# A change to a kernel

A Trainium2 kernel in Tile. Each change is traced through the code before it is run; then its result is given, and at the end why.

## The inputs

From the reference program:

~~~python
D_MODEL = 1024
BATCH = 1
SEQ = 128
DEPTH = 2
DEC_BATCH = 1
DEC_SEQ = 1024
PAST_LEN = 128
GRID_W = 64
Q_BLOCK = 128
D_MIX = D_MODEL
DIFF_HEADS = 4
DIFF_HEAD_DIM = 32
DIFF_V_DIM = 2 * DIFF_HEAD_DIM
DIFF_W = DIFF_HEADS * DIFF_V_DIM
S5_CH = 16
S5_W = D_MIX // 4
S5_GROUPS = S5_W // S5_CH
S5_STATE = 64
MLA_HEADS = 8
MLA_NOPE = 64
MLA_ROPE = 32
MLA_V = 64
MLA_Q_RANK = D_MODEL // 4
MLA_KV_RANK = D_MODEL // 8
MLA_W = MLA_HEADS * MLA_V
FFN_HIDDEN = ((8 * D_MODEL + 3 * 256 - 1) // (3 * 256)) * 256
IN_SIZES = (DIFF_HEADS * 2 * DIFF_HEAD_DIM, DIFF_HEADS * 2 * DIFF_HEAD_DIM, DIFF_W,
            S5_W, MLA_Q_RANK, MLA_KV_RANK, MLA_ROPE)
IN_W = sum(IN_SIZES)
IN_OFFSETS = tuple(sum(IN_SIZES[:i + 1]) for i in range(len(IN_SIZES) - 1))
ALPHA = (2 * DEPTH) ** 0.25
BETA = (8 * DEPTH) ** -0.25
LN_EPS = 1e-5
RMS_EPS = 1e-6
ROPE_BASE = 10000.0
kernel_name = "hybrid_diff_s5_mla_prefix_dit_step"
F32 = jnp.float32
~~~

The reference program's inputs, by name, type and shape:

~~~text
x_prompt: float32 [1, 128, 1024]
x_sample: float32 [1, 1024, 1024]
c: float32 [1, 1024]
cache_diff_k: float32 [1, 2, 128, 4, 64]
cache_diff_v: float32 [1, 2, 128, 4, 64]
cache_mla_ckv: float32 [1, 2, 128, 128]
cache_mla_krope: float32 [1, 2, 128, 32]
state_s5: float32 [1, 2, 2, 16, 64, 2]
c_ctx: float32 [1024]
w_ada: float32 [2, 1024, 6144]
b_ada: float32 [2, 6144]
w_in: float32 [2, 1024, 1440]
w_out: float32 [2, 1024, 1024]
diff_lq1: float32 [2, 32]
diff_lk1: float32 [2, 32]
diff_lq2: float32 [2, 32]
diff_lk2: float32 [2, 32]
diff_norm_g: float32 [2, 64]
s5_lam_re: float32 [2, 2, 16, 64]
s5_lam_im: float32 [2, 2, 16, 64]
s5_log_dt: float32 [2, 2, 16]
s5_b_re: float32 [2, 2, 16, 64, 16]
s5_b_im: float32 [2, 2, 16, 64, 16]
s5_c_re: float32 [2, 2, 16, 16, 64]
s5_c_im: float32 [2, 2, 16, 16, 64]
s5_d: float32 [2, 16, 16]
s5_w_glu: float32 [2, 256, 256]
mla_q_norm_g: float32 [2, 256]
mla_w_uq: float32 [2, 256, 768]
mla_kv_norm_g: float32 [2, 128]
mla_w_uk: float32 [2, 128, 512]
mla_w_uv: float32 [2, 128, 512]
ln1_g: float32 [2, 1024]
ln1_b: float32 [2, 1024]
ln2_g: float32 [2, 1024]
ln2_b: float32 [2, 1024]
ffn_w_gate: float32 [2, 1024, 2816]
ffn_w_up: float32 [2, 1024, 2816]
ffn_w_down: float32 [2, 2816, 1024]
~~~

## The kernel

This version passes the check below. Parts that the changes do not touch are left out, as marked.

~~~python
import math
from contextlib import ExitStack
import numpy as np
import concourse.bass as bass
import concourse.tile as tile
from concourse import mybir
from concourse._compat import with_exitstack
F32 = mybir.dt.float32
F32R = mybir.dt.float32r
I32 = mybir.dt.int32
AF = mybir.ActivationFunctionType
OP = mybir.AluOpType
AX = mybir.AxisListType
PSUM = bass.MemoryType.PSUM
DRAM = bass.MemoryType.DRAM
L = 2
D = 1024
KD = D // 128
NS = 1024
NP = 128
N = NS + NP
NT = N // 128
CH = 384
NCH = N // CH
SPLIT = NS - 2 * CH
PAST = 128
NK = NS + PAST
NKALL = NK + NP
H_DIFF = 4
H_MLA = 8
G = 16
NCS = NS // 8
NCP = NP // 8
NC_ = NCS + NCP
FT = 22
PARTS = [(0, 4), (4, 8), (8, 12), (12, 16), (16, 19), (19, 22)]
ALPHA = (2 * L) ** 0.25
EPS_LN = 1e-5 / (ALPHA * ALPHA)
EPS_RMS = 1e-6
MAGIC = 12582912.0
TWO_PI = 2.0 * math.pi
SC_D = 32 ** -0.5
SC_M = 96 ** -0.5
def _split3(v):
    hi = np.float32(v)
    hi = (hi.view(np.uint32) & np.uint32(0xFFFFF000)).view(np.float32)
    r = v - float(hi)
    mid = (np.float32(r).view(np.uint32) & np.uint32(0xFFFFF000)).view(np.float32)
    return float(hi), float(mid), float(np.float32(r - float(mid)))
@with_exitstack
def dit_step(ctx, tc, ins, outs):
    nc = tc.nc
    vec, act, pool, pe, sp = nc.vector, nc.scalar, nc.gpsimd, nc.tensor, nc.sync
    def open_pool(name, space=None, side=None):
        kw = dict(name=name, bufs=1, reuse_waits="tile")
        if space is not None:
            kw["space"] = space
        if side is not None:
            kw["side"] = side
        g = tc.tile_pool(**kw)
        return g, g.__enter__()
    def close(g):
        g.__exit__(None, None, None)
    def dma(out, in_):
        return sp.dma_start(out, in_)
    def raw(ap):
        return ap.bitcast(F32)
    def split(hi, lo, src, eng, hi_eng=None):
        if hi_eng is None:
            act.copy(hi, src)
        else:
            hi_eng.tensor_copy(hi, src)
        eng.tensor_tensor(lo, src, raw(hi), op=OP.subtract)
    def mm3(ps, wh, wl, xh, xl, first, last):
        pe.matmul(ps, wh, xh, start=first, stop=False)
        pe.matmul(ps, wh, xl, start=False, stop=False)
        pe.matmul(ps, wl, xh, start=False, stop=last)
    uid = [0]
    def T(p, shape, dt, tag, bufs=1):
        uid[0] += 1
        return p.tile(shape, dt, tag=tag, bufs=bufs, name=f"{tag}_{uid[0]}")
    _, con = open_pool("con", side="right")
    ctx.callback(close, _)
    gW, W = open_pool("W", side="right")
    ctx.callback(close, gW)
    gD, dr = open_pool("dr", space=DRAM)
    ctx.callback(close, gD)
    ident = T(con, [128, 128], F32, "ident")
    dma(ident, ins["ident"])
    onec = T(con, [128, 2], F32, "onec")
    vec.memset(onec, 1.0)
    lnp = T(con, [128, 4, L, KD], F32, "lnp")
    dma(lnp, ins["lnp"])
    bada = T(con, [128, L, 48], F32, "bada")
    dma(bada, ins["bada"])
    mods = [T(con, [128, 48, 2], F32, f"mods{l}") for l in range(L)]
    lams = T(con, [128, L], F32, "lams")
    def rsqrt(p, v, n, tag):
        s = T(p, [128, n], I32, tag + "s", 2)
        vec.tensor_scalar(s, v.bitcast(I32), 1, None, op0=OP.logical_shift_right)
        y = T(p, [128, n], F32, tag + "y", 2)
        vec.tensor_scalar(y.bitcast(I32), s, -1.0, float(0x5F3759DF), op0=OP.mult, op1=OP.add)
        a = T(p, [128, n], F32, tag + "a", 2)
        for _ in range(3):
            vec.tensor_tensor(a, y, y, op=OP.mult)
            vec.scalar_tensor_tensor(a, a, -0.5, v, op0=OP.mult, op1=OP.mult)
            vec.scalar_tensor_tensor(y, a, 1.5, y, op0=OP.add, op1=OP.mult)
        return y
    def exp_exact(p, out, x, n, tag):
        xc = T(p, [128, n], F32, tag + "c")
        vec.tensor_scalar(xc, x, -87.0, 88.0, op0=OP.max, op1=OP.min)
        k = T(p, [128, n], F32, tag + "k")
        vec.tensor_scalar(k, xc, 1.0 / math.log(2.0), MAGIC, op0=OP.mult, op1=OP.add)
        vec.tensor_scalar(k, k, -MAGIC, None, op0=OP.add)
        c1, c2, c3 = _split3(math.log(2.0))
        r = T(p, [128, n], F32, tag + "r")
        vec.scalar_tensor_tensor(r, k, -c1, xc, op0=OP.mult, op1=OP.add)
        vec.scalar_tensor_tensor(r, k, -c2, r, op0=OP.mult, op1=OP.add)
        vec.scalar_tensor_tensor(r, k, -c3, r, op0=OP.mult, op1=OP.add)
        e = T(p, [128, n], I32, tag + "e")
        vec.tensor_scalar(e, k, 127.0, 8388608.0, op0=OP.add, op1=OP.mult)
        q = T(p, [128, n], F32, tag + "q")
        vec.tensor_scalar(q, r, 1.0 / math.factorial(8), None, op0=OP.mult)
        for j in range(7, 0, -1):
            vec.scalar_tensor_tensor(q, q, 1.0 / math.factorial(j), r, op0=OP.add, op1=OP.mult)
        vec.scalar_tensor_tensor(out, q, 1.0, e.bitcast(F32), op0=OP.add, op1=OP.mult)
    XS = [T(dr, [KD, 128, N], F32, f"xs{l}") for l in range(L)]
    MX = [T(dr, [KD, 128, N], F32, f"mx{l}") for l in range(L)]
    QD = [T(dr, [2, 256, N], F32, f"qd{l}") for l in range(L)]
    KDR = [T(dr, [2, 256, NKALL], F32, f"kd{l}") for l in range(L)]
    KRD = [T(dr, [2, 32, NKALL], F32, f"krd{l}") for l in range(L)]
    UD = [T(dr, [G, 16, 8, NC_], F32, f"ud{l}") for l in range(L)]
    YD = [T(dr, [G, 16, 8, NC_], F32, f"yd{l}") for l in range(L)]
    BAT = [T(dr, [2, G, 128, 192], F32, f"bat{l}") for l in range(L)]
    WMD = [T(dr, [2, 128, G, 2, 128], F32, f"wmd{l}") for l in range(L)]
    KCD = [T(dr, [16, 15, 256], F32, f"kcd{l}") for l in range(L)]
    TBL = [T(dr, [2, 64, G, 2, 145], F32, f"tbl{l}") for l in range(L)]
    R8D = [T(dr, [2, 128, G], F32, f"r8d{l}") for l in range(L)]
    cond = T(con, [128, KD, 2], F32, "cond")
    dma(cond, ins["cond"])
    act.activation(cond, cond, AF.Silu)
    gA, ada = open_pool("ada", side="right")
    def ada_block(l, blk, eng):
        accs = [T(ada, [128, 512], F32, f"aa{c}") for c in range(2)]
        for k in range(KD):
            w = T(ada, [128, 512], F32, "aw", 2)
            dma(w, ins["w_ada"][l, k * 128:(k + 1) * 128, blk * 512:(blk + 1) * 512])
            for c in range(2):
                sc = cond[:, k, c:c + 1]
                if k == 0:
                    eng.tensor_scalar(accs[c], w, sc, None, op0=OP.mult)
                elif eng is vec:
                    vec.scalar_tensor_tensor(accs[c], w, sc, accs[c], op0=OP.mult, op1=OP.add)
                else:
                    t = T(ada, [128, 512], F32, "at")
                    eng.tensor_scalar(t, w, sc, None, op0=OP.mult)
                    eng.tensor_tensor(accs[c], accs[c], t, op=OP.add)
        return accs
    def ada_sum(l, blk, accs, ps):
        for c in range(2):
            for j in range(4):
                pe.matmul(ps[:, 2 * j + c:2 * j + c + 1], accs[c][:, j * 128:(j + 1) * 128], onec[:, 0:1],
                          start=True, stop=True)
        for c in range(2):
            vec.tensor_tensor(mods[l][:, blk * 4:blk * 4 + 4, c],
                              ps[:, 0:8].rearrange("p (j c) -> p j c", c=2)[:, :, c],
                              bada[:, l, blk * 4:blk * 4 + 4], op=OP.add)
        m = blk // 2
        if m in (1, 4):
            sl = mods[l][:, blk * 4:blk * 4 + 4, :]
            vec.tensor_scalar(sl, sl, 1.0, None, op0=OP.add)
        elif m in (2, 5):
            sl = mods[l][:, blk * 4:blk * 4 + 4, :]
            vec.tensor_scalar(sl, sl, 1.0 / ALPHA, None, op0=OP.mult)
    def cond_ranges(ch):
        if ch < NCH - 1:
            return [(0, CH, 0)]
        return [(0, SPLIT, 0), (SPLIT, CH, 1)]
    def make_h(l, which, ch, k, src, Hp):
        sh, sc = (0, 8) if which == 0 else (24, 32)
        h = T(Hp, [128, CH], F32, "hf", 2)
        for a, b, c in cond_ranges(ch):
            vec.tensor_scalar(h[:, a:b], src[:, a:b], mods[l][:, sc + k, c:c + 1], mods[l][:, sh + k, c:c + 1],
                              op0=OP.mult, op1=OP.add)
        hi = T(Hp, [128, CH], F32R, "hh", 24)
        lo = T(Hp, [128, CH], F32R, "hl", 24)
        split(hi, lo, h, pool)
        return hi, lo
    def load_w(src, kn, lo_eng=None):
        r = T(W, [128, 1024], F32, "wr", 3)[:, :kn * 128]
        dma(r, src)
        h = T(W, [128, 1024], F32R, "wh", 2)[:, :kn * 128]
        lo = T(W, [128, 1024], F32R, "wl", 2)[:, :kn * 128]
        split(h, lo, r, lo_eng or vec)
        return ([h[:, k * 128:(k + 1) * 128] for k in range(kn)],
                [lo[:, k * 128:(k + 1) * 128] for k in range(kn)])
    def linear(ps, w, xh, xl):
        kn = len(w[0])
        for k in range(kn):
            mm3(ps, w[0][k], w[1][k], xh[k], xl[k], k == 0, k == kn - 1)
    gP, pm = open_pool("pm", PSUM)
    gH, Hp = open_pool("H", side="left")
    gAcc, Ap = open_pool("acc", side="left")
    acc = [[T(Ap, [128, CH], F32, "acc", 24) for k in range(KD)] for ch in range(NCH)]
    mps = T(pm, [128, 8, 8], F32, "mm", 4)
    for half in range(2):
        p2 = [T(pm, [2, 512], F32, "ln", 4) for _ in range(2)]
        for k in range(KD):
            w = T(W, [128, 1024], F32, "wr", 3)
            dma(w, ins["w_ada"][0, k * 128:(k + 1) * 128, half * 1024:(half + 1) * 1024])
            for j in range(2):
                pe.matmul(p2[j], cond[:, k, :], w[:, j * 512:(j + 1) * 512], start=k == 0, stop=k == KD - 1)
        row = T(Ap, [2, 1024], F32, "row", 2)
        for j in range(2):
            act.copy(row[:, j * 512:(j + 1) * 512], p2[j])
        for j in range(8):
            mb = T(pm, [128, 2], F32, "mm", 4)
            pe.transpose(mb, row[:, j * 128:(j + 1) * 128], ident[:2, :2])
            i = half * 8 + j
            if half == 0:
                vec.tensor_scalar(mods[0][:, i, :], mb, bada[:, 0, i:i + 1], None, op0=OP.add)
            else:
                vec.tensor_scalar(mods[0][:, i, :], mb, bada[:, 0, i:i + 1], 1.0, op0=OP.add, op1=OP.add)
    H = [[None] * KD for _ in range(NCH)]
    for ch in range(NCH):
# ... lines 226 to 230 left out
        for k in range(KD):
            ps = T(pm, [128, CH], F32, "mm", 4)
            for t in range(3):
                pe.transpose(ps[:, t * 128:(t + 1) * 128], toks[t][:, k * 128:(k + 1) * 128], ident)
            act.copy(acc[ch][k], ps)
            dma(XS[0][k, :, ch * CH:(ch + 1) * CH], acc[ch][k])
            H[ch][k] = make_h(0, 0, ch, k, acc[ch][k], Hp)
    close(gAcc)
    for l in range(L):
        gZ, Z = open_pool("z1", side="left")
        _s5_prep(tc, dict(T=T, dma=dma, Z=Z, pm=pm, ins=ins, l=l, ident=ident, exp_exact=exp_exact,
                             BAT=BAT[l], WMD=WMD[l], KCD=KCD[l], TBL=TBL[l], R8D=R8D[l]))
# ... lines 243 to 247 left out
        vec.tensor_reduce(ls, lp, op=OP.add, axis=AX.X)
        le = T(Z, [128, 2], F32, "le")
        exp_exact(Z, le, ls, 2, "lx")
        lam_init = 0.8 - 0.6 * math.exp(-0.3 * l)
        vec.tensor_tensor(lams[:, l:l + 1], le[:, 0:1], le[:, 1:2], op=OP.subtract)
        vec.tensor_scalar(lams[:, l:l + 1], lams[:, l:l + 1], lam_init, None, op0=OP.add)
        for m in range(6):
# ... lines 255 to 257 left out
            for ch in range(NCH):
                ps = T(pm, [128, CH], F32, "mm", 4)
                linear(ps, w, [H[ch][k][0] for k in range(KD)], [H[ch][k][1] for k in range(KD)])
                if m < 2:
                    act.copy(us[:, :, ch * 48:(ch + 1) * 48].rearrange("p s c -> p c s"),
                             ps.rearrange("p (c s) -> p c s", s=8))
                    continue
                x = T(Z, [128, CH], F32, "rx", 2)
                act.copy(x, ps)
                tb = T(Z, [128, 2, CH], F32, "rt", 2)
                dma(tb, ins["rope_d"][:, :, ch * CH:(ch + 1) * CH])
# ... lines 269 to 330 left out
        for half, (c0, cn) in enumerate(((0, 384), (384, 288))):
# ... lines 332 to 339 left out
            for t in range(NT):
# ... lines 341 to 349 left out
                if half == 0:
                    act.copy(vd[:, kt, :], ps[:, 0:256])
                    vec.tensor_copy(kv[:, t, :], ps[:, 256:384])
                    act.activation(junk[:, 0:128], ps[:, 256:384], AF.Square, accum_out=ssk[:, t:t + 1])
                else:
                    vec.tensor_copy(ql[:, t, :], ps[:, 0:256])
                    act.activation(junk, ps[:, 0:256], AF.Square, accum_out=ssq[:, t:t + 1])
                    act.copy(krx[:, t, :], ps[:, 256:288])
        dma(outs["new_diff_v"][l], vd[:, 9, :])
        vec.tensor_scalar(ssk, ssk, 1.0 / 128, EPS_RMS, op0=OP.mult, op1=OP.add)
# ... lines 360 to 377 left out
        vec.tensor_tensor(t2, x2, tk[:, 1], op=OP.mult)
        vec.tensor_tensor(krp[:, 0:8, 64:80], t1, t2, op=OP.subtract)
        t3 = T(Z, [128, 8, 16], F32, "t3")
        t4 = T(Z, [128, 8, 16], F32, "t4")
        vec.tensor_tensor(t3, x2, tk[:, 0], op=OP.mult)
        vec.tensor_tensor(t4, x1, tk[:, 1], op=OP.mult)
        vec.tensor_tensor(krp[:, 0:8, 80:96], t3, t4, op=OP.add)
        vec.tensor_copy(krp[:, 8, 64:96], krx[:, 8, :])
        dma(outs["new_mla_krope"][l], krx[:, 8, :])
# ... lines 387 to 414 left out
        def scores(q_ap, k_ap, nk, passes):
            s = T(pa, [128, 3, 512], F32, "s", 2)
            cn = min(nk, 384)
            for c in range(nk // cn):
                for i, (a, b) in enumerate(passes):
                    pe.matmul(s[:, c, :cn], q_ap[a], k_ap[b][:, c * cn:(c + 1) * cn], start=i == 0,
                              stop=i == len(passes) - 1)
            return s[:, 0:nk // cn, 0:cn], nk // cn, cn
        def softmax_exp(p, sv, ncn, cn, scale, tag):
            m = T(p, [128, 1], F32, tag + "m", 2)
            vec.tensor_reduce(m, sv, op=OP.max, axis=AX.XY)
            nb = T(p, [128, 1], F32, tag + "nb", 2)
            vec.tensor_scalar(nb, m, -scale, None, op0=OP.mult)
            e = T(p, [128, NK], F32, tag + "e", 2)
            sm = T(p, [128, 1], F32, tag + "l", 2)
            act.activation(e[:, :ncn * cn].rearrange("p (a b) -> p a b", a=ncn), sv, AF.Exp, bias=nb, scale=scale,
                           accum_out=sm)
            return e, sm
        def diff_tile(h, i, qs, ks):
# ... lines 434 to 446 left out
            pool.tensor_scalar(e1[:, :nk], e1[:, :nk], w, None, op0=OP.mult)
            pool.tensor_tensor(e0[:, :nk], e0[:, :nk], e1[:, :nk], op=OP.subtract)
            nkt = nk // 128
            o = T(pa, [128, 512], F32, "t", 2)[:, 0:64]
            kts = list(range(nkt)) if smp else [9]
            for t0 in range(0, nkt, 4):
                n = min(4, nkt - t0)
                pt = T(pa, [128, 512], F32, "t", 2)
                for j in range(n):
                    pe.transpose(pt[:, j * 128:(j + 1) * 128], e0[:, (t0 + j) * 128:(t0 + j + 1) * 128], ident)
                aT = T(X, [128, 512], F32, "aT", 3)
                act.copy(aT[:, :n * 128], pt[:, :n * 128])
                for j in range(n):
                    pe.matmul(o, aT[:, j * 128:(j + 1) * 128], vd[:, kts[t0 + j], h * 64:(h + 1) * 64],
                              start=t0 + j == 0, stop=t0 + j == nkt - 1)
            act.activation(otok[:, i, h * 64:(h + 1) * 64], o, AF.Copy, scale=r0)
        for h in range(H_DIFF):
            qs, ks = [], []
# ... lines 465 to 476 left out
        _s5_core(tc, dict(T=T, dma=dma, X=X, pa=pa, ins=ins, outs=outs, l=l, UD=UD[l], YD=YD[l], BAT=BAT[l],
                          WMD=WMD[l], KCD=KCD[l], TBL=TBL[l], R8D=R8D[l]))
# ... lines 479 to 484 left out
        vec.tensor_reduce(so, sq, op=OP.add, axis=AX.X)
# ... lines 486 to 505 left out
        for ch in range(NCH):
            ge, gh, gl = [], [], []
            for k in range(2):
                yt = T(X, [128, 8, 48], F32, "yt", 2)
                dma(yt, YD[l].rearrange("g n t c -> (g n) t c")[k * 128:(k + 1) * 128, :, ch * 48:(ch + 1) * 48])
                y = T(X, [128, CH], F32, "yg", 4)
                act.activation(y.rearrange("p (c t) -> p c t", t=8), yt[:, ::-1, :].rearrange("p t c -> p c t"),
                               AF.Gelu_apprx_tanh)
                a = T(X, [128, CH], F32R, "ygh", 4)
# ... lines 515 to 519 left out
            for m in range(2):
# ... lines 521 to 523 left out
                sg = T(X, [128, CH], F32, "sg", 2)
                act.activation(sg, ps, AF.Sigmoid)
                pool.tensor_tensor(sg, sg, ge[m], op=OP.mult)
                dma(MX[l][2 + m, :, ch * CH:(ch + 1) * CH], sg)
# ... lines 528 to 556 left out
        def keys_pair(hp):
            for c0, cn in ((0, 512), (512, 512), (1024, 256)):
                ps = T(pa, [128, 512], F32, "t", 2)
                mm3(ps[:, :cn], wukh[:, hp * 128:(hp + 1) * 128], wukl[:, hp * 128:(hp + 1) * 128],
                    cvh[:, c0:c0 + cn], cvl[:, c0:c0 + cn], True, True)
                for j in range(2):
                    split(kth[j][0:64, c0:c0 + cn], ktl[j][0:64, c0:c0 + cn], ps[j * 64:(j + 1) * 64, :cn], vec)
# ... lines 564 to 578 left out
        def mla_block(h, t0, n, wq):
# ... lines 580 to 587 left out
                sv, ncn, cn = scores([qh[0:96, sl], qo[0:96, sl]], kk, nk, [(0, 0), (0, 1), (1, 0)])
                e, sm = softmax_exp(X, sv, ncn, cn, SC_M, f"m{i}")
                r = T(X, [128, 1], F32, "mr", 4)
                vec.reciprocal(r, sm)
                pool.tensor_scalar(e[:, :nk], e[:, :nk], r, None, op0=OP.mult)
                ps_.append(e)
            w = n * 128
            o = T(pa, [128, 512], F32, "t", 2)[:, :w]
            nkt = len(kts)
            for g0 in range(0, nkt, 2):
                gn = min(2, nkt - g0)
                pt = T(pa, [128, 512], F32, "t", 2)
                for j in range(gn):
                    for i in range(n):
                        pe.transpose(pt[:, j * w + i * 128:j * w + (i + 1) * 128],
                                     ps_[i][:, (g0 + j) * 128:(g0 + j + 1) * 128], ident)
                eh = T(X, [128, 512], F32R, "eh", 4)
                el = T(X, [128, 512], F32R, "el", 4)
                split(eh[:, :gn * w], el[:, :gn * w], pt[:, :gn * w], vec)
                for j in range(gn):
                    st = vv[:, kts[g0 + j], h].rearrange("p a d -> p (a d)")
                    f, la = g0 + j == 0, g0 + j == nkt - 1
                    pe.matmul(o, st, eh[:, j * w:(j + 1) * w], start=f, stop=False)
                    pe.matmul(o, st, el[:, j * w:(j + 1) * w], start=False, stop=la)
            ob = T(X, [64, 256], F32, "ob", 2)[:, :w]
            act.copy(ob, o[64:128])
            om = T(X, [64, 256], F32, "om", 2)[:, :w]
            vec.tensor_tensor(om, o[0:64], ob, op=OP.add)
            dma(MX[l][4 + h // 2, (h % 2) * 64:(h % 2 + 1) * 64, t0 * 128:t0 * 128 + w], om)
        for h in range(H_MLA):
            if h % 2 == 0:
                keys_pair(h // 2)
            wr = T(W, [128, 1024], F32, "wr", 3)[:, :256]
            dma(wr, ins["w_uq"][l, h])
            wq = (T(X, [128, 256], F32R, "wqh", 2), T(X, [128, 256], F32R, "wql", 2))
            split(wq[0], wq[1], wr, pool)
            for t0, n in ((0, 2), (2, 2), (4, 2), (6, 2), (8, 1)):
                mla_block(h, t0, n, wq)
        if l == 0:
            for blk in range(4, 12):
                accs = ada_block(0, blk, pool)
                ada_sum(0, blk, accs, T(pa, [128, 512], F32, "t", 2))
        close(gX)
        close(gZk)
        close(gP)
        gP, pm = open_pool("pm", PSUM)
        gH, Hp = open_pool("H", side="left")
        gAcc, Ap = open_pool("acc", side="left")
        gF, Fp = open_pool("ffn", side="left")
        acc = [[T(Ap, [128, CH], F32, "acc", 24) for k in range(KD)] for ch in range(NCH)]
        for ch in range(NCH):
            for k in range(KD):
                dma(acc[ch][k], XS[l][k, :, ch * CH:(ch + 1) * CH])
        Mx = [[None] * KD for _ in range(NCH)]
        for ch in range(NCH):
            for k in range(KD):
                r = T(Hp, [128, CH], F32, "hf", 2)
                dma(r, MX[l][k, :, ch * CH:(ch + 1) * CH])
                hi = T(Hp, [128, CH], F32R, "hh", 24)
                lo = T(Hp, [128, CH], F32R, "hl", 24)
                split(hi, lo, r, pool)
                Mx[ch][k] = (hi, lo)
        def add_gated(ps, ch, m, gate):
            for a, b, c in cond_ranges(ch):
                vec.scalar_tensor_tensor(acc[ch][m][:, a:b], ps[:, a:b], mods[l][:, gate + m, c:c + 1],
                                         acc[ch][m][:, a:b], op0=OP.mult, op1=OP.add)
        def layer_norm(ch, gi, last):
            tt = []
            for t in range(3):
                ps = T(pm, [128, D], F32, "lnw", 2)
                for k in range(KD):
                    pe.transpose(ps[:, k * 128:(k + 1) * 128], acc[ch][k][:, t * 128:(t + 1) * 128], ident)
                st = T(Fp, [128, 2, 6], F32, "st", 2)
                for j in range(2):
                    vec.bn_stats(st[:, j], ps[:, j * 512:(j + 1) * 512])
                mv = T(Fp, [128, 2], F32, "mv", 2)
                vec.bn_aggr(mv, st)
                ve = T(Fp, [128, 1], F32, "ve", 2)
                vec.tensor_scalar(ve, mv[:, 1:2], EPS_LN, None, op0=OP.add)
                rs = rsqrt(Fp, ve, 1, "lr")
                nb = T(Fp, [128, 1], F32, "nb", 2)
                vec.scalar_tensor_tensor(nb, mv[:, 0:1], -1.0, rs, op0=OP.mult, op1=OP.mult)
                tk = T(Fp, [128, D], F32, "tok", 3)
                act.activation(tk, ps, AF.Identity, scale=rs, bias=nb)
                if last:
                    vec.tensor_tensor(tk, tk, gb[:, 0], op=OP.mult)
                    pool.tensor_tensor(tk, tk, gb[:, 1], op=OP.add)
                    dma(outs["y"][(ch * 3 + t) * 128:(ch * 3 + t + 1) * 128, :], tk)
                tt.append(tk)
            if last:
                return
            for k in range(KD):
                ps = T(pm, [128, CH], F32, "mm", 4)
                for t in range(3):
                    pe.transpose(ps[:, t * 128:(t + 1) * 128], tt[t][:, k * 128:(k + 1) * 128], ident)
                act.activation(acc[ch][k], ps, AF.Identity, scale=lnp[:, gi, l, k:k + 1],
                               bias=lnp[:, gi + 1, l, k:k + 1])
        for chs in ((0, 1), (2,)):
            for m in range(KD):
                w = load_w(ins["w_out"][l, m], KD)
                for ch in chs:
                    ps = T(pm, [128, CH], F32, "mm", 4)
                    linear(ps, w, [Mx[ch][k][0] for k in range(KD)], [Mx[ch][k][1] for k in range(KD)])
                    add_gated(ps, ch, m, 16)
            for ch in chs:
                layer_norm(ch, 0, False)
                for k in range(KD):
                    H[ch][k] = make_h(l, 1, ch, k, acc[ch][k], Hp)
        last = l == L - 1
        if last:
            gb = T(Fp, [128, 2, D], F32, "gb")
            dma(gb[:, 0], ins["ln2_row"][0].to_broadcast([128, D]))
            dma(gb[:, 1], ins["ln2_row"][1].to_broadcast([128, D]))
        Hn = [[None] * KD for _ in range(NCH)]
        for pi, (j0, j1) in enumerate(PARTS):
            hid = [[None] * (j1 - j0) for _ in range(NCH)]
            for j in range(j0, j1):
                wg = load_w(ins["w_gu"][l, j], KD)
                wu = load_w(ins["w_gu"][l, FT + j], KD)
                for ch in range(NCH):
                    xh = [H[ch][k][0] for k in range(KD)]
                    xl = [H[ch][k][1] for k in range(KD)]
                    pg = T(pm, [128, CH], F32, "mm", 4)
                    linear(pg, wg, xh, xl)
                    sg = T(Fp, [128, CH], F32, "sg", 2)
                    act.activation(sg, pg, AF.Silu)
                    pu = T(pm, [128, CH], F32, "mm", 4)
                    linear(pu, wu, xh, xl)
                    vec.tensor_tensor(sg, pu, sg, op=OP.mult)
                    hi = T(Fp, [128, CH], F32R, "fh", 13)
                    lo = T(Fp, [128, CH], F32R, "fl", 13)
                    split(hi, lo, sg, pool)
                    hid[ch][j - j0] = (hi, lo)
            fin = pi == len(PARTS) - 1
            for chs in (((0, 1), (2,)) if fin else ((0, 1, 2),)):
                for m in range(KD):
                    w = load_w(ins["w_dn"][l, m, :, j0 * 128:j1 * 128], j1 - j0)
                    for ch in chs:
                        ps = T(pm, [128, CH], F32, "mm", 4)
                        linear(ps, w, [x[0] for x in hid[ch]], [x[1] for x in hid[ch]])
                        add_gated(ps, ch, m, 40)
                if fin:
                    for ch in chs:
                        layer_norm(ch, 2, last)
                        if not last:
                            for k in range(KD):
                                dma(XS[l + 1][k, :, ch * CH:(ch + 1) * CH], acc[ch][k])
                                Hn[ch][k] = make_h(l + 1, 0, ch, k, acc[ch][k], Hp)
            if l == 0 and pi < 4:
                for blk in range(pi * 3, pi * 3 + 3):
                    accs = ada_block(1, blk, vec)
                    ada_sum(1, blk, accs, T(pm, [128, 512], F32, "mm", 4))
        H = Hn
        close(gF)
        close(gAcc)
        if l == 0:
            close(gA)
    close(gH)
    close(gP)
def _s5_prep(tc, e):
    nc = tc.nc
    vec, act, pool, pe = nc.vector, nc.scalar, nc.gpsimd, nc.tensor
    T, dma, P, pm, ins, l, ident = e["T"], e["dma"], e["Z"], e["pm"], e["ins"], e["l"], e["ident"]
    exp_exact = e["exp_exact"]
    def V(tag, shape=(128, 32)):
        return T(P, list(shape), F32, "p_" + tag)
    par = V("par", (128, 3, 32))
    dma(par, ins["s5_par"][l])
    lre, lim, ldt = par[:, 0], par[:, 1], par[:, 2]
    sgn = V("sgn", (128, 1))
    dma(sgn, ins["sgn"])
    dt = V("dt")
    exp_exact(P, dt, ldt, 32, "px")
    x = V("x")
    vec.tensor_tensor(x, lre, dt, op=OP.mult)
    mag = V("mag")
    exp_exact(P, mag, x, 32, "px")
    ang = V("ang")
    vec.tensor_tensor(ang, lim, dt, op=OP.mult)
    k = V("k")
    vec.tensor_scalar(k, ang, 1.0 / TWO_PI, MAGIC, op0=OP.mult, op1=OP.add)
    vec.tensor_scalar(k, k, -MAGIC, None, op0=OP.add)
    for c in _split3(TWO_PI):
        vec.scalar_tensor_tensor(ang, k, -c, ang, op0=OP.mult, op1=OP.add)
    vec.tensor_scalar(ang, ang, 3.1415925, -3.1415925, op0=OP.min, op1=OP.max)
    co, si = V("co"), V("si")
    act.activation(si, ang, AF.Sin)
    vec.scalar_tensor_tensor(ang, ang, -1.0, ang, op0=OP.mult, op1=OP.max)
    vec.tensor_scalar(ang, ang, -1.0, math.pi / 2, op0=OP.mult, op1=OP.add)
    act.activation(co, ang, AF.Sin)
    PR, PI = V("PR", (128, 32, 9)), V("PI", (128, 32, 9))
    vec.memset(PR[:, :, 0], 1.0)
    vec.memset(PI[:, :, 0], 0.0)
    vec.tensor_tensor(PR[:, :, 1], mag, co, op=OP.mult)
    vec.tensor_tensor(PI[:, :, 1], mag, si, op=OP.mult)
    ta, tb = V("ta", (128, 32, 4)), V("tb", (128, 32, 4))
    for a, b0, n in ((1, 1, 1), (2, 1, 2), (4, 1, 4)):
        br = [128, 32, n]
        ar, ai = PR[:, :, a:a + 1].to_broadcast(br), PI[:, :, a:a + 1].to_broadcast(br)
        xr, xi = PR[:, :, b0:b0 + n], PI[:, :, b0:b0 + n]
        t1, t2 = ta[:, :, :n], tb[:, :, :n]
        vec.tensor_tensor(t1, ar, xr, op=OP.mult)
        vec.tensor_tensor(t2, ai, xi, op=OP.mult)
        vec.tensor_tensor(PR[:, :, a + b0:a + b0 + n], t1, t2, op=OP.subtract)
        vec.tensor_tensor(t1, ar, xi, op=OP.mult)
        vec.tensor_tensor(t2, ai, xr, op=OP.mult)
        vec.tensor_tensor(PI[:, :, a + b0:a + b0 + n], t1, t2, op=OP.add)
    t1, t2 = ta[:, :, 0], tb[:, :, 0]
    for _ in range(3):
        vec.tensor_tensor(mag, mag, mag, op=OP.mult)
        vec.tensor_tensor(t1, co, co, op=OP.mult)
        vec.tensor_tensor(t2, si, si, op=OP.mult)
        vec.scalar_tensor_tensor(si, si, 2.0, co, op0=OP.mult, op1=OP.mult)
        vec.tensor_tensor(co, t1, t2, op=OP.subtract)
    for d in range(2):
        dma(e["R8D"][d], mag[:, d * 16:(d + 1) * 16])
    C, S = V("C", (128, 2064)).rearrange("p (g c) -> p g c", c=129), V("S", (128, 2064)).rearrange("p (g c) -> p g c", c=129)
    vec.memset(C[:, :, 0], 1.0)
    vec.memset(S[:, :, 0], 0.0)
    for d in range(2):
        r = slice(d * 64, d * 64 + 64)
        vec.tensor_copy(C[r, :, 1], co[r, d * 16:(d + 1) * 16])
        vec.tensor_copy(S[r, :, 1], si[r, d * 16:(d + 1) * 16])
    u1, u2, v1, v2 = (V(f"w{j}", (128, 1024)).rearrange("p (g c) -> p g c", c=64) for j in range(4))
    for j in range(7):
        n = 1 << j
        br = [128, G, n]
        cn, sn = C[:, :, n:n + 1].to_broadcast(br), S[:, :, n:n + 1].to_broadcast(br)
        xr, xi = C[:, :, 1:n + 1], S[:, :, 1:n + 1]
        vec.tensor_tensor(u1[:, :, :n], cn, xr, op=OP.mult)
        vec.tensor_tensor(u2[:, :, :n], sn, xi, op=OP.mult)
        pool.tensor_tensor(v1[:, :, :n], cn, xi, op=OP.mult)
        pool.tensor_tensor(v2[:, :, :n], sn, xr, op=OP.mult)
        vec.tensor_tensor(C[:, :, n + 1:2 * n + 1], u1[:, :, :n], u2[:, :, :n], op=OP.subtract)
        pool.tensor_tensor(S[:, :, n + 1:2 * n + 1], v1[:, :, :n], v2[:, :, :n], op=OP.add)
    for d in range(2):
        r = slice(d * 64, d * 64 + 64)
        na, nb = (NCS, NCP) if d == 0 else (NCP, NCS)
        for cs, src in ((0, C), (1, S)):
            dma(e["TBL"][d, :, :, cs, 0:na + 1], src[r, :, 0:na + 1])
            dma(e["TBL"][d, :, :, cs, na + 1:145], src[r, :, 1:nb + 1])
    nr = V("nr")
    vec.tensor_scalar(nr, PR[:, :, 1], -1.0, None, op0=OP.add)
    den = V("den")
    vec.tensor_tensor(den, lre, lre, op=OP.mult)
    vec.tensor_tensor(x, lim, lim, op=OP.mult)
    vec.tensor_tensor(den, den, x, op=OP.add)
    vec.reciprocal(den, den)
    fr, fi = V("fr"), V("fi")
    ni = PI[:, :, 1]
    vec.tensor_tensor(fr, nr, lre, op=OP.mult)
    vec.tensor_tensor(x, ni, lim, op=OP.mult)
    vec.tensor_tensor(fr, fr, x, op=OP.add)
    vec.tensor_tensor(fr, fr, den, op=OP.mult)
    vec.tensor_tensor(fi, ni, lre, op=OP.mult)
    vec.tensor_tensor(x, nr, lim, op=OP.mult)
    vec.tensor_tensor(fi, fi, x, op=OP.subtract)
    vec.tensor_tensor(fi, fi, den, op=OP.mult)
    fis, frs = V("fis"), V("frs")
    vec.tensor_scalar(fis, fi, sgn, None, op0=OP.mult)
    vec.tensor_scalar(frs, fr, sgn, None, op0=OP.mult)
    bb = V("bc", (128, 2, 32, 16))
    dma(bb, ins["s5_b"][l])
    sh = [128, 32, 16]
    bc = lambda a: a[:, :, None].to_broadcast(sh)
    X1, X2, tt = V("X1", sh), V("X2", sh), V("tt", sh)
    Y1, Y2 = bb[:, 0], bb[:, 1]
    vec.tensor_tensor(X1, Y1, bc(fr), op=OP.mult)
    vec.tensor_tensor(tt, Y2, bc(fis), op=OP.mult)
    vec.tensor_tensor(X1, X1, tt, op=OP.subtract)
    vec.tensor_tensor(X2, Y2, bc(frs), op=OP.mult)
    vec.tensor_tensor(tt, Y1, bc(fi), op=OP.mult)
    vec.tensor_tensor(X2, X2, tt, op=OP.add)
    vec.tensor_scalar(X2, X2, -1.0, None, op0=OP.mult)
    cc = V("bc", (128, 2, 32, 16))
    dma(cc, ins["s5_c"][l])
    Z1, Z2 = V("Z1", sh), V("Z2", sh)
    vec.tensor_scalar(Z1, cc[:, 0], sgn, None, op0=OP.mult)
    vec.tensor_scalar(Z2, cc[:, 1], -1.0, None, op0=OP.mult)
    dd = V("dd", (128, 16, 16))
    dma(dd, ins["s5_d"][l])
    dm = V("dm", (128, 16))
    dma(dm, ins["dmask"])
    vec.tensor_tensor(dd, dd, dm[:, None, :].to_broadcast([128, 16, 16]), op=OP.mult)
    zp = V("zp", (128, 8, 16, 8))
    pool.memset(zp, 0.0)
    kf, kb = V("kf", (128, 16, 16)), V("kb", (128, 16, 16))
    for hf in range(2):
        gs = slice(hf * 8, hf * 8 + 8)
        ba = []
        bas = V("C", (128, 2064))[:, :2048].rearrange("p (d g h s) -> p d g h s", d=2, g=8, h=16)
        for d in range(2):
            q = slice(d * 16 + hf * 8, d * 16 + hf * 8 + 8)
            b4 = [128, 8, 16, 8]
            pw = (lambda a: a[:, q, 7::-1]) if d == 0 else (lambda a: a[:, q, 0:8])
            pr = pw(PR)[:, :, None, :].to_broadcast(b4)
            pi = pw(PI)[:, :, None, :].to_broadcast(b4)
            a = bas[:, d]
            t = V("w0", (128, 1024)).rearrange("p (g h s) -> p g h s", g=8, h=16)
            vec.tensor_tensor(a, X1[:, q, :, None].to_broadcast(b4), pr, op=OP.mult)
            vec.tensor_tensor(t, X2[:, q, :, None].to_broadcast(b4), pi, op=OP.mult)
            vec.tensor_tensor(a, a, t, op=OP.add)
            ba.append(a)
            for g0 in range(0, 8, 4):
                ps = T(pm, [128, 4, 128], F32, "mm", 4)
                for j in range(4):
                    pe.transpose(ps[:, j], a[:, g0 + j].rearrange("p h s -> p (h s)"), ident)
                bt = T(P, [128, 4, 192], F32, "p_bat", 1)
                act.copy(bt[:, :, 0:128], ps)
                act.mul(bt[:, :, 128:192], ps[:, :, 0:64], -1.0)
                dma(e["BAT"][d, hf * 8 + g0:hf * 8 + g0 + 4].rearrange("g p c -> p g c"), bt)
        pool.tensor_copy(zp[:, :, :, 0], X1[:, gs, :])
        psf = T(pm, [128, 8, 16], F32, "mm", 4)
        psb = T(pm, [128, 8, 16], F32, "mm", 4)
        fl = lambda a: a.rearrange("p h s -> p (h s)")
        for j in range(8):
            g = hf * 8 + j
            pe.matmul(psf[:, j], fl(ba[0][:, j]), Z1[:, g], start=True, stop=True)
            pe.matmul(psb[:, j], fl(ba[1][:, j]), Z1[:, 16 + g], start=True, stop=False)
            pe.matmul(psb[:, j], fl(zp[:, j]), Z1[:, g], start=False, stop=True)
        act.copy(kf[:, gs], psf)
        vec.tensor_tensor(kb[:, gs], psb, dd[:, gs], op=OP.add)
        for d in range(2):
            q = slice(d * 16 + hf * 8, d * 16 + hf * 8 + 8)
            b4 = [128, 8, 16, 8]
            pw = (lambda a: a[:, q, 8:0:-1]) if d == 0 else (lambda a: a[:, q, 1:9])
            pr = pw(PR)[:, :, None, :].to_broadcast(b4)
            pi = pw(PI)[:, :, None, :].to_broadcast(b4)
            z1 = Z1[:, q, :, None].to_broadcast(b4)
            z2 = Z2[:, q, :, None].to_broadcast(b4)
            for which, eng in ((0, vec), (1, pool)):
                a = V(f"w{2 * which + 1}", (128, 1024)).rearrange("p (g h s) -> p g h s", g=8, h=16)
                t = V(f"w{2 * which}", (128, 1024)).rearrange("p (g h s) -> p g h s", g=8, h=16)
                if which == 0:
                    eng.tensor_tensor(a, z1, pr, op=OP.mult)
                    eng.tensor_tensor(t, z2, pi, op=OP.mult)
                    eng.tensor_tensor(a, a, t, op=OP.add)
                else:
                    eng.tensor_tensor(a, z2, pr, op=OP.mult)
                    eng.tensor_tensor(t, z1, pi, op=OP.mult)
                    eng.tensor_tensor(a, a, t, op=OP.subtract)
                dma(e["WMD"][d, :, gs, which, :], a.rearrange("p g n t -> p g (n t)"))
    dma(e["KCD"][:, 0:8], kf.rearrange("p g n -> p (g n)"))
    dma(e["KCD"][:, 7:15], kb.rearrange("p g n -> p (g n)"))
def _s5_core(tc, e):
    nc = tc.nc
    vec, act, pool, pe = nc.vector, nc.scalar, nc.gpsimd, nc.tensor
    T, dma, X, pa, ins, outs, l = (e[k] for k in ("T", "dma", "X", "pa", "ins", "outs", "l"))
    tt = T(X, [128, 8, G, 16], F32, "s_tt")
    kc = e["KCD"]
    dma(tt.rearrange("p t g n -> p (t g n)"),
        bass.AP(tensor=kc.tensor, offset=kc.offset, ap=[[15 * 256, 16], [256, 8], [1, 2048]]))
    tp = T(X, [128, G, 16, 8], F32, "s_tp")
    pool.tensor_copy(tp, tt.rearrange("p t g n -> p g n t"))
    h0 = T(X, [128, 2, G], F32, "s_h0")
    dma(h0, ins["s5_h0"][l])
    r8 = T(X, [128, 2, G], F32, "s_r8")
    for d in range(2):
        dma(r8[:, d], e["R8D"][d])
    msk = T(X, [128, 2, 145], F32, "s_mk")
    dma(msk, ins["s5_mask"])
    fin = T(X, [128, 2, G], F32, "s_fin")
    NG = 2
    for b in range(G // NG):
        g0 = b * NG
        u = T(X, [128, NG, NC_], F32, "s_u", 2)
        U = e["UD"]
        dma(u, bass.AP(tensor=U.tensor, offset=U.offset + g0 * 16 * 8 * NC_,
                       ap=[[NC_, 128], [16 * 8 * NC_, NG], [1, NC_]]))
        gc = []
# ... lines 958 to 1008 left out
        for j in range(NG):
            y = T(pa, [128, 512], F32, "t", 2)[:, 0:NC_]
            pe.matmul(y, tp[:, g0 + j].rearrange("p n t -> p (n t)"), u[:, j], start=True, stop=False)
            for d in range(2):
                gcos, gsin, wm = gc[d]
                pe.matmul(y, wm[:, j, 0], gcos[:, j], start=False, stop=False)
                pe.matmul(y, wm[:, j, 1], gsin[:, j], start=False, stop=d == 1)
            act.copy(ys[:, j], y)
        Y = e["YD"]
        dma(bass.AP(tensor=Y.tensor, offset=Y.offset + g0 * 16 * 8 * NC_,
# ... lines 1019 to 1030 left out
    vec.tensor_scalar(fs, fs, sgn, None, op0=OP.mult)
    vec.tensor_tensor(fin, fin, fs, op=OP.subtract)
    dma(outs["new_s5"][l], fin)
def _rope_tables():
    rows = NS // 64
    row = np.repeat(np.arange(rows, dtype=np.float32), 64)
    col = np.tile(np.arange(64, dtype=np.float32), rows)
    inv = (np.float32(10000.0) ** (-np.arange(8, dtype=np.float32) / np.float32(8))).astype(np.float32)
    ang = np.concatenate([row[:, None] * inv, col[:, None] * inv], -1).astype(np.float32)
    return np.cos(ang.astype(np.float64)).astype(np.float32), np.sin(ang.astype(np.float64)).astype(np.float32)
def _constants():
    cos, sin = _rope_tables()
    c = {"ident": np.eye(128, dtype=np.float32)}
    co = np.concatenate([cos.T, np.ones((16, NP), np.float32)], 1)
    si = np.concatenate([sin.T, np.zeros((16, NP), np.float32)], 1)
    cos32 = np.concatenate([co, co], 0)
    sin32 = np.concatenate([-si, si], 0)
    c["rope_d"] = np.stack([np.tile(cos32, (4, 1)), np.tile(sin32, (4, 1))], 1)
    c["rope_m"] = np.concatenate([np.ones((64, N), np.float32), cos32, sin32], 0)
# ... lines 1050 to 1071 left out
    def tiles(w):
        ll, kk, mm = w.shape
        return w.reshape(ll, kk // 128, 128, mm // 128, 128).transpose(0, 3, 2, 1, 4).reshape(
            ll, mm // 128, 128, kk)
# ... lines 1076 to 1108 left out
_OUTS = {"y": (N, D), "new_diff_k": (L, NP, 256), "new_diff_v": (L, NP, 256), "new_mla_ckv": (L, NP, 128),
         "new_mla_krope": (L, NP, 32), "new_s5": (L, 128, 2, G)}
def kernel(**inputs):
# ... lines 1112 to 1116 left out
    for name, v in arrays.items():
        feed[f"in_{name}_dram"] = v
        ins[name] = nc.dram_tensor(f"in_{name}_dram", v.shape, mybir.dt.from_np(v.dtype), kind="ExternalInput").ap()
    for name, shape in _OUTS.items():
        outs[name] = nc.dram_tensor(f"out_{name}_dram", shape, F32, kind="ExternalOutput").ap()
# ... lines 1122 to 1130 left out
~~~

## The check

Each version is built for the chip and then run in the instruction-level simulator with its race detector on. The run must end, and the outputs must be finite and agree with the reference within bounds. A version can fail by a data race, a semaphore race, a deadlock, NaN or inf, wrong values, a read of memory that it has not written, or a refusal by the build. The simulator fills memory that was never written with NaN and refuses most reads of bytes that still belong to an earlier tile. Tile gives a tile its slot at its first write; tiles of one tag take their slots in the order in which the code first writes them, while other ready work may be reordered; a deadlock over slots is found when the kernel is built.

## Change 1, to the kernel above

~~~diff
--- before.py
+++ after.py
@@ -38,7 +38,6 @@
 EPS_LN = 1e-5 / (ALPHA * ALPHA)
 EPS_RMS = 1e-6
 MAGIC = 12582912.0
-TWO_PI = 2.0 * math.pi
 SC_D = 32 ** -0.5
 SC_M = 96 ** -0.5
 def _split3(v):
@@ -765,16 +764,40 @@
     ang = V("ang")
     vec.tensor_tensor(ang, lim, dt, op=OP.mult)
     k = V("k")
-    vec.tensor_scalar(k, ang, 1.0 / TWO_PI, MAGIC, op0=OP.mult, op1=OP.add)
+    vec.tensor_scalar(k, ang, 2.0 / math.pi, MAGIC, op0=OP.mult, op1=OP.add)
     vec.tensor_scalar(k, k, -MAGIC, None, op0=OP.add)
-    for c in _split3(TWO_PI):
+    for c in _split3(math.pi / 2):
         vec.scalar_tensor_tensor(ang, k, -c, ang, op0=OP.mult, op1=OP.add)
-    vec.tensor_scalar(ang, ang, 3.1415925, -3.1415925, op0=OP.min, op1=OP.max)
+    odd, neg, h = V("fis"), V("frs"), V("den")
+    vec.tensor_scalar(h, k, 0.5, -0.25, op0=OP.mult, op1=OP.add)
+    vec.tensor_scalar(h, h, MAGIC, -MAGIC, op0=OP.add, op1=OP.add)
+    vec.scalar_tensor_tensor(odd, h, -2.0, k, op0=OP.mult, op1=OP.add)
+    vec.tensor_scalar(k, h, 0.5, -0.25, op0=OP.mult, op1=OP.add)
+    vec.tensor_scalar(k, k, MAGIC, -MAGIC, op0=OP.add, op1=OP.add)
+    vec.scalar_tensor_tensor(neg, k, -2.0, h, op0=OP.mult, op1=OP.add)
+    vec.tensor_scalar(neg, neg, -2.0, 1.0, op0=OP.mult, op1=OP.add)
+    a2, si0, co0 = V("x"), V("nr"), V("fr")
+    vec.tensor_tensor(a2, ang, ang, op=OP.mult)
+    f = math.factorial
+    vec.tensor_scalar(si0, a2, 1.0 / f(9), None, op0=OP.mult)
+    for c in (-1.0 / f(7), 1.0 / f(5), -1.0 / f(3)):
+        vec.scalar_tensor_tensor(si0, si0, c, a2, op0=OP.add, op1=OP.mult)
+    vec.scalar_tensor_tensor(si0, si0, 1.0, ang, op0=OP.add, op1=OP.mult)
+    vec.tensor_scalar(co0, a2, -1.0 / f(10), None, op0=OP.mult)
+    for c in (1.0 / f(8), -1.0 / f(6), 1.0 / f(4), -0.5):
+        vec.scalar_tensor_tensor(co0, co0, c, a2, op0=OP.add, op1=OP.mult)
+    vec.tensor_scalar(co0, co0, 1.0, None, op0=OP.add)
+    even = V("fi")
+    vec.tensor_scalar(even, odd, -1.0, 1.0, op0=OP.mult, op1=OP.add)
+    vec.tensor_tensor(even, even, neg, op=OP.mult)
+    vec.tensor_tensor(odd, odd, neg, op=OP.mult)
     co, si = V("co"), V("si")
-    act.activation(si, ang, AF.Sin)
-    vec.scalar_tensor_tensor(ang, ang, -1.0, ang, op0=OP.mult, op1=OP.max)
-    vec.tensor_scalar(ang, ang, -1.0, math.pi / 2, op0=OP.mult, op1=OP.add)
-    act.activation(co, ang, AF.Sin)
+    vec.tensor_tensor(si, si0, even, op=OP.mult)
+    vec.tensor_tensor(co, co0, even, op=OP.mult)
+    vec.tensor_tensor(co0, co0, odd, op=OP.mult)
+    vec.tensor_tensor(si0, si0, odd, op=OP.mult)
+    vec.tensor_tensor(si, si, co0, op=OP.add)
+    vec.tensor_tensor(co, co, si0, op=OP.subtract)
     PR, PI = V("PR", (128, 32, 9)), V("PI", (128, 32, 9))
     vec.memset(PR[:, :, 0], 1.0)
     vec.memset(PI[:, :, 0], 0.0)
~~~

### Trace

1. The diff in order.
 - Hunk 1 deletes the module constant `TWO_PI`.
 - Hunk 2a, in `_s5_prep`: `k` is now the rounded count of quarter turns, the three-part reduction uses `math.pi / 2`, and the clamp of `ang` is gone.
 - Hunk 2b takes `odd, neg, h = V("fis"), V("frs"), V("den")`, tags `p_fis`, `p_frs`, `p_den`, each [128, 32] F32, and derives parity and sign.
 - Hunk 2c takes `a2, si0, co0 = V("x"), V("nr"), V("fr")`, tags `p_x`, `p_nr`, `p_fr`, and evaluates two polynomials.
 - Hunk 2d takes `even = V("fi")`, tag `p_fi`.
 - Hunk 2e replaces both `AF.Sin` activations by Vector products into `co` and `si`.
 - No PSUM, DMA or hand-written semaphore is touched.

2. Is `TWO_PI` still read? Its printed readers were the scale of `k` and `_split3(TWO_PI)`, both rewritten. Parts of `_constants` and `_layout` are left out; nothing is assumed about them. On the printed lines no reader remains.

3. Does the quadrant arithmetic hold? `k` is an integer in fp32.
 - For `k = 4`: `h = 2 - 0.25 = 1.75`, which adding and removing `MAGIC` rounds to 2; `odd = -4 + 4 = 0`.
 - For `k = 5`: `h = 2.25` rounds to 2; `odd = 1`.
 - For `k = -1`: `h = -0.75` rounds to -1; `odd = 2 - 1 = 1`.
 - The second pass gives `neg` as the parity of `h`, and then `-2*neg + 1` is +1 or -1. For `k = 3`, `h = 1`, and the new `k = 0.25` rounds to 0, so `neg = 1` and the sign is -1.
 
 `h` is therefore floor(k/2) and `neg` is its parity sign. The adds use `MAGIC` in an fp32 ALU, as the passing reduction did.

4. Do the recombinations give sin and cos? With r the reduced angle, `si = sin r * even + cos r * odd` and `co = cos r * even - sin r * odd`.
 - k mod 4 = 0: (sin r, cos r).
 - 1: `odd = 1`, giving (cos r, -sin r).
 - 2: `even = -1`, giving (-sin r, -cos r).
 - 3: `odd = -1`, giving (-cos r, sin r).
 
 All four are right. `co` reads `co0` before `co0` is multiplied by `odd`, and `si` reads `si0` before its own product with `odd`. The order of writes keeps the wanted operands.

5. Is the series accurate without the clamp? |r| is about 0.785 at most. The sine series to degree 9 leaves about r^11/11!, near 2e-9; the cosine to degree 10 leaves less. Each loop adds a coefficient and then multiplies by `a2`, ending in `(si0 + 1.0) * ang` and `co0 + 1.0`. Both match the Taylor forms. There is no source of NaN here.

6. Are the operands legal? Every added instruction is on Vector, over [128, 32] F32 SBUF tiles starting at partition 0, with immediates as scalars. Two SBUF inputs start in one quadrant, so the Vector-engine hang clause in the Trainium skill's "VectorE: DVE Perf Modes" does not apply. Neighbouring read-after-write pairs are between tracked tiles, for which Tile emits waits.

7. Which borrowed tags have clean lifetimes? Each `V` call makes a new tile by `T(P, list(shape), F32, "p_" + tag)` with `bufs=1`, so each tag has one slot.
 - `p_den`: `h` is last read in `scalar_tensor_tensor(neg, k, -2.0, h, ...)`. The later `den = V("den")` is first written afterwards.
 - `p_nr`: `si0` ends at `co = co - si0`; the later `nr` is written from `PR` after that.
 - `p_fr`: `co0` ends at `si = si + co0`; `fr` comes later.
 - `p_fi`: `even` ends before `fi`.
 - `p_fis`, `p_frs`: `odd` and `neg` end before `fis` and `frs`.
 
 For these six the old tile's last access comes before the new tile's first write, so each slot is handed over.

8. Does `p_x` behave likewise? Here the order differs, because an older tile is already under that tag. First comes `x = V("x")`, written by `vec.tensor_tensor(x, lre, dt, op=OP.mult)` and read by `exp_exact(P, mag, x, 32, "px")`. This is tile X_0, and it takes the only slot. The changed code then makes tile X_1 as `a2`, first written by `vec.tensor_tensor(a2, ang, ang, op=OP.mult)`. The Python name `x` is not rebound. Further down, unchanged, stand `vec.tensor_tensor(x, lim, lim, op=OP.mult)`, `vec.tensor_tensor(den, den, x, op=OP.add)`, `vec.tensor_tensor(x, ni, lim, op=OP.mult)` and finally `vec.tensor_tensor(fi, fi, x, op=OP.subtract)`. All of them name X_0.

9. Can X_0 be released before `a2` needs the slot? A tile's release depends on all its accessors, so X_0 is held until `fi = fi - x`. `a2` cannot be written until that release. Could the scheduler run those late accesses early? `x = lim*lim` could be hoisted, but `x = ni * lim` reads `ni = PI[:, :, 1]`, written by `vec.tensor_tensor(PI[:, :, 1], mag, si, op=OP.mult)`. `si` is `si0 * even + co0 * odd`, and `si0` starts from `a2`.

10. The cycle: the first write of `a2` waits for the release of X_0; that release waits for `x = ni * lim`; it waits for `PI`, then `si`, then `si0`, then `a2`. Each edge is a true data dependency or the slot rule, so no reordering opens it. It arises at l = 0, in the first call of `_s5_prep`.

11. Could it instead be a stale read of X_0? That would need the slot to be given away while X_0 still has accessors ahead, which the release rule excludes. The other reused tags show no such pattern: `cc = V("bc", ...)` follows the last read of `Y1` and `Y2`, and `V("C", ...)` as `bas` follows the `TBL` transfers.

12. Weighing: the arithmetic, operands and six other borrowed tags hold. The single fault is `a2` sharing `p_x` with the still-live `x`, which is certain on every schedule. The forecast is a slot deadlock, found while the kernel is built.

Verdict before the run: it deadlocks (chance of passing: 3 in 100).

### Result

The version deadlocked.

~~~text
DeadlockException: Deadlock detected!
Tile wh_321_1228 (needed by I-1230, InstTensorCopy from kernel.py::69) is waiting for a slot of tag 'wh' of pool 'W' (bufs=2); all of that tag's slots are held by wh_307_1056, wh_314_1142.
Tile wr_396_1627 (needed by I-1628, InstDMACopy from kernel.py::64) is waiting for a slot of tag 'wr' of pool 'W' (bufs=3); all of that tag's slots are held by wr_320_1226, wr_346_1362, wr_372_1498.
Tile p_bc_247_811 (needed by I-812, InstDMACopy from kernel.py::64) is waiting for a slot of tag 'p_bc' of pool 'z1' (bufs=1); all of that tag's slots are held by p_bc_243_799.
Tile rt_339_1341 (needed by I-1342, InstDMACopy from kernel.py::64) is waiting for a slot of tag 'rt' of pool 'z1' (bufs=2); all of that tag's slots are held by rt_325_1259, rt_332_1300.
Tile p_x_221_646 (needed by I-649, InstTensorTensor from kernel.py::780) is waiting for a slot of tag 'p_x' of pool 'z1' (bufs=1); all of that tag's slots are held by p_x_209_604.
Tile aw_2876_10133 (needed by I-10134, InstDMACopy from kernel.py::64) is waiting for a slot of tag 'aw' of pool 'ada' (bufs=2); all of that tag's slots are held by aw_2872_10121, aw_2873_10125.
Tile aa0_2870_10119 (needed by I-10123, InstTensorScalarPtr from kernel.py::150) is waiting for a slot of tag 'aa0' of pool 'ada' (bufs=1); all of that tag's slots are held by aa0_2845_10045.
Tile aa1_2871_10120 (needed by I-10124, InstTensorScalarPtr from kernel.py::150) is waiting for a slot of tag 'aa1' of pool 'ada' (bufs=1); all of that tag's slots are held by aa1_2846_10046.
Tile at_2875_10130 (needed by I-10131, InstTensorScalarPtr from kernel.py::155) is waiting for a slot of tag 'at' of pool 'ada' (bufs=1); all of that tag's slots are held by at_2874_10127.
If the tiles on a line above must be live at the same time, raise bufs= for their tag or give some of them another tag.
  line 1145, in kernel: with tile.TileContext(nc) as tc:
~~~

## Trying a fix

Steps 8 to 10 found it: `p_x_221_646` is `a2`, first written by I-649 at line 780, and `p_x_209_604`, the holder of the only slot (bufs=1), is `x`. A repair can give `a2` storage outside that wait; `x` itself costs no space.

~~~diff
--- before.py
+++ after.py
@@ -777,5 +777,5 @@
     vec.scalar_tensor_tensor(neg, k, -2.0, h, op0=OP.mult, op1=OP.add)
     vec.tensor_scalar(neg, neg, -2.0, 1.0, op0=OP.mult, op1=OP.add)
-    a2, si0, co0 = V("x"), V("nr"), V("fr")
+    a2, si0, co0 = x, V("nr"), V("fr")
     vec.tensor_tensor(a2, ang, ang, op=OP.mult)
     f = math.factorial
~~~

With `a2` naming the tile of `x`, no second `p_x` tile exists. `exp_exact` reads the old value before the square overwrites it, and `x` is rewritten by `lim*lim` only after the cosine loop's last read. No space is added. The remaining risk is arithmetic that the deadlock hid, chiefly the fused `MAGIC, -MAGIC` rounding, which needs fp32 between its two operations. That risk looks small. Chance of passing: 91 in 100.

The patched version passed the check.

The run confirms that the patched version meets the check's bounds, with the fused `MAGIC, -MAGIC` pairs included; it was not run on a chip. The patch cures the fault: each call of `_s5_prep` makes only one tile under `p_x`, and the square overwrites it after the last reader of its old value, `exp_exact`. No part of the change is given up. A fresh tag for `a2` would also remove the wait, at 128 bytes per partition; that form was not run.

## Why change 1 failed

A slot passes to a new tile of its tag only when every accessor of the old tile is done, also those that the code writes after the new tile's first write. That is Tile's release per tile, and the message names both tiles. In the kernel before the change, `V("x")` was called once per call of `_s5_prep`, and this protected the late reuses of `x`.

On a chip. The build stops while the instructions are being ordered, so no program exists and nothing reaches a chip.

The trace in hindsight. The forecast was right. Steps 8 to 10 decided it, and they hold. Step 2 left the unseen parts of `_constants` and `_layout` open; the patched version, which also lacks `TWO_PI`, passed the check. That pass also settles, within the check's bounds, the accuracy without the clamp and the reuse of the tags `p_den`, `p_nr`, `p_fr`, `p_fi`, `p_fis` and `p_frs`, which the patched version keeps.

To carry over. When a change borrows a one-slot tag for scratch, look for every later use of the older tile under its old Python name; if any such use must wait, directly or through other tiles, for the new tile's first write, the slot can never be handed over.
